# Two mixing layers, a gated feed-forward and a top-two eight-expert layer

A Trainium2 kernel in Tile, and a series of changes to it. Each change is traced through the code, then its result is given.

The kernel runs two mixing layers with a gated feed-forward between them, then routes 256 latent tokens to two of eight experts and normalises the sum in `x2t`. In the expert part each pair in `steps` names an expert rank and one of seven column chunks: `up_big` or `up_small` fills `pj` banks, the result is turned through a `pp` bank, and one step later `lower` accumulates it. `close` weighs a finished accumulator by `m5` into a tile of tag `a` and queues it in `jobs`; `scatter` splits one job into the single slot of tag `y`, and `spill` adds it to `x2t` through the one-hot tiles in `back`. Expert weights come through `feeder`, which loads pieces in `plan` order and splits those of the big ranks, using two rings of slots. Tile supplies the semaphores and the slot waits, and `strict[0]` keeps ACT, DVE, PE and SP in program order through the step loop.

## The inputs

The reference program's inputs, by name, type and shape:

~~~text
x: float32 [1, 256, 1024]
c: float32 [1, 1024]
ctx: float32 [1, 256, 1024]
c_ctx: float32 [1024]
w_mod: float32 [2, 1024, 6144]
b_mod: float32 [2, 6144]
norm1_g: float32 [2, 1024]
norm2_g: float32 [2, 1024]
w_in: float32 [2, 1024, 4128]
gla_gate_w2: float32 [2, 2, 16, 256]
gla_gate_b: float32 [2, 2, 256]
gla_norm_g: float32 [2, 128]
hgrn_norm_g: float32 [2, 128]
hgrn_lb: float32 [2, 2, 512]
w_out: float32 [2, 1024, 1024]
ffn_w1: float32 [1, 1024, 2816]
ffn_w3: float32 [1, 1024, 2816]
ffn_w2: float32 [1, 2816, 1024]
moe_router: float32 [1, 1024, 8]
moe_w1: float32 [1, 8, 1024, 3584]
moe_w3: float32 [1, 8, 1024, 3584]
moe_w2: float32 [1, 8, 3584, 1024]
final_norm_g: float32 [1024]
~~~

## The kernel

This version passes the check below. Parts that the changes do not touch are left out, as marked.

~~~python
from contextlib import ExitStack
import concourse.bass as bass
from concourse import mybir
from concourse.bass import ds
F32 = mybir.dt.float32
F32R = mybir.dt.float32r
BF16 = mybir.dt.bfloat16
I32 = mybir.dt.int32
U8 = mybir.dt.uint8
AF = mybir.ActivationFunctionType
ALU = mybir.AluOpType
AX = mybir.AxisListType
PSUM = bass.MemoryType.PSUM
D, T, KT = 1024, 256, 8
W, R = 64, 4
NE, DE = 8, 3584
EPS = 1e-6
FT = 22
GROUPS = ((0, 8), (8, 16), (16, 22))
LAT, CTX, ALL = slice(0, 256), slice(256, 512), slice(0, 512)
SL = (LAT, CTX)
V_BMOD, V_N1, V_N2, V_GB, V_GLAG, V_HGG, V_LB, V_C, NV = 0, 96, 112, 128, 136, 138, 140, 156, 172
C_ID, C_ONE, C_TRI, C_IOTA, C_IOTH, C_EL, NC_ = 0, 128, 256, 384, 512, 640, 704
NBIG = 5
NPRE = 9
AHEAD = 2
EARLY = 1
def body(ctx, tc, I, out, dbg=None):
# ... lines 29 to 31 left out
        def __init__(self, engine):
            self.engine = engine
        def __getattr__(self, name):
            fn = getattr(self.engine, name)
            def call(*args, **kw):
                ins = fn(*args, **kw)
                return tc.keep_in_program_order(ins) if strict[0] else ins
            return call
    ACT, DVE, PE, SP = Queue(nc.scalar), Queue(nc.vector), Queue(nc.tensor), Queue(nc.sync)
    POOL = nc.gpsimd
    def pool(name, bufs=1, space=None, stack=ctx, side=None):
        kw = {} if space is None else {"space": space}
        if side:
            kw.update(side=side, reuse_waits="tile")
        return stack.enter_context(tc.tile_pool(name=name, bufs=bufs, **kw))
    cst = pool("cst")
# ... lines 48 to 51 left out
    def sb(p, shape, dt, tag, bufs=None):
        uid[0] += 1
        kw = {} if bufs is None else {"bufs": bufs}
        return p.tile(shape, dt, name=f"{tag}_{uid[0]}", tag=tag, **kw)
    BANKS = {"pj": 4, "pp": 2, "po": 2}
    def bank(tag):
        uid[0] += 1
        return ps.tile([128, 512], F32, name=f"{tag}_{uid[0]}", tag=tag, bufs=BANKS[tag])
    def mm(o, a, b, start, stop):
        return PE.matmul(o, a, b, start=start, stop=stop)
    def mm3(o, a, b, start, stop):
        (ah, al), (bh, bl) = a, b
        mm(o, ah, bh, start, False)
        mm(o, ah, bl, False, False)
        mm(o, al, bh, False, stop)
    def split(hi, lo, src):
        return ACT.activation(hi, src, AF.Copy), DVE.tensor_sub(lo, src, hi.bitcast(F32))
    raw_ring = {"n": 0, "pools": [(raws, 2)]}
    spl_ring = {"n": 0, "pools": [(spl, 3)]}
    def turn_of(ring):
        i = ring["n"] % sum(n for _, n in ring["pools"])
        ring["n"] += 1
        for p, n in ring["pools"]:
            if i < n:
                return p
            i -= n
    def chunk(src, a, b):
        w = sb(turn_of(raw_ring), [128, a, b], F32, "w")
        if src is not None:
            SP.dma_start(w, src)
        return w
    plan, emitted, taken, limit, ahead = [], [], [0], [None], [AHEAD]
    def emit(src, a, b, whole=False):
        w = chunk(src() if callable(src) else src, a, b)
        m = (a + 1) // 2
# ... lines 87 to 96 left out
    def feed():
        for item in plan:
            yield from emit(*item)
    feeder = feed()
    def weights(a, b, src=None):
# ... lines 102 to 105 left out
        else:
            for _ in emit(src, a, b):
                taken[0] += 1
        def at(k, c=slice(0, b)):
            i = first + k // m
            n = i + ahead[0]
            if limit[0] is not None:
                n = max(i, min(n, limit[0]))
            while src is None and len(emitted) <= n and next(feeder, 0) is None:
                pass
            return tuple(x[:, k % m, c] for x in emitted[i])
# ... lines 117 to 128 left out
    def view(t, off, dims):
        return bass.AP(t.tensor, t.offset + off, [list(t.ap[0])] + [list(d) for d in dims])
    def rsqrt(p, src, shape, width):
        v, y, t = (sb(p, shape, F32, n, 2) for n in ("rqv", "rqy", "rqt"))
        DVE.tensor_scalar(v, src, -0.5 / width, -0.5 * EPS, op0=ALU.mult, op1=ALU.add)
        DVE.tensor_scalar(y.bitcast(I32), v.bitcast(I32), -0.5, 519526879.0, op0=ALU.mult, op1=ALU.add)
        for _ in range(3):
            DVE.tensor_mul(t, y, y)
            DVE.tensor_mul(t, t, v)
            DVE.scalar_tensor_tensor(y, t, 1.5, y, op0=ALU.add, op1=ALU.mult)
        return y
# ... lines 140 to 156 left out
    def expert(n, r, c):
        if r == 0:
            return I[n][0, c]
        return I[n][ds(chosen[r], 1), c].rearrange("o p a b -> p (o a) b")
# ... lines 161 to 167 left out
    vec = cst.tile([128, NV], F32, name="vec")
    con = cst.tile([128, NC_], F32, name="con")
    hst = ExitStack()
    ph1 = pool("ph1", 1, stack=hst)
    xT = ph1.tile([128, KT, 512], F32, name="xT")
    msk = ph1.tile([128, 5, 32], I32, name="msk")
    gw2 = ph1.tile([32, 2, 2, 256], F32, name="gw2")
    cbc = ph1.tile([128, 2, D], F32, name="cbc")
    junk = ph1.tile([128, D], BF16, name="junk")
# ... lines 177 to 181 left out
    quarter = cst.tile([128, 128], F32, name="quarter")
    DVE.tensor_reduce(quarter[:, 0:1], ident.rearrange("p (g c) -> p c g", c=32)[:, 0:1], axis=AX.X, op=ALU.add)
    DVE.tensor_copy(quarter[:, 1:128], quarter[:, 0:1].to_broadcast([128, 127]))
    eps = cst.tile([128, 1], F32, name="eps")
    one = cst.tile([128, 1], F32, name="one")
    epsh = cst.tile([128, 1], F32, name="epsh")
# ... lines 188 to 190 left out
    mods = {(l, s): cst.tile([128, 48], F32, name=f"mod{l}{s}") for l in range(2) for s in range(2)}
    def bias_mods(l, s, a, b):
        m = mods[l, s][:, a:b]
        DVE.tensor_add(m, m, vec[:, V_BMOD + 48 * l + a:V_BMOD + 48 * l + b])
    def mod_tile(p, l, j, w=None):
        if w is None:
            w = sb(p, [128, D], F32, "wm", 2)
            SP.dma_start(w, I["wmod"][l, j])
        for s in ((0, 1) if (l == 0 or j < 16) else (0,)):
            DVE.scalar_tensor_tensor(junk, w, 1.0, cbc[:, s], op0=ALU.mult, op1=ALU.mult,
                                     accum_out=mods[l, s][:, j:j + 1])
            if j % 8 == 7:
                bias_mods(l, s, j - 7, j + 1)
    def mod(l, s, i):
        return mods[l, s][:, 8 * i:8 * i + 8]
    def rsqrt_act(p, src, shape, width):
        v, y, t = (sb(p, shape, F32, n, 1) for n in ("rsv", "rsy", "rst"))
        ACT.activation(y, src, AF.Abs_reciprocal_sqrt, bias=eps[0:shape[0]], scale=1.0 / width)
        ACT.activation(v, src, AF.Identity, bias=epsh[0:shape[0]], scale=-0.5 / width)
        DVE.tensor_mul(t, y, y)
        DVE.tensor_mul(t, t, v)
        DVE.scalar_tensor_tensor(y, t, 1.5, y, op0=ALU.add, op1=ALU.mult)
        return y
# ... lines 214 to 229 left out
    def gain(p, l, s, which):
        g = vec[:, (V_N1 if which == 0 else V_N2) + 8 * l:][:, 0:8]
        amp = sb(p, [128, 8], F32, "amp", 2)
        DVE.scalar_tensor_tensor(amp, mod(l, s, 3 * which + 1), 1.0, g, op0=ALU.add, op1=ALU.mult)
        return amp
# ... lines 235 to 246 left out
    def norm(*args):
        for _ in norm_pieces(*args):
            pass
    hp = pool("hp", 1, stack=hst)
    hT = hp.tile([128, KT, 512], F32R, name="hh"), hp.tile([128, KT, 512], F32R, name="hl")
# ... lines 252 to 254 left out
    ccol = p0.tile([128, KT, 32], F32, name="ccol")
    sel = p0.tile([128, 2], F32, name="sel")
# ... lines 257 to 259 left out
    DVE.tensor_reduce(sel, ident.rearrange("p (g c) -> p c g", c=32)[:, 0:2], axis=AX.X, op=ALU.add)
    def start_weights(src, n, own=False):
        raw = sb(p0, [128, KT, n], F32, "raw", 1) if own else chunk(src, KT, n)
        if own:
            SP.dma_start(raw, src)
        m = 1024 // n
        def parts():
            r = []
            for k in range(0, KT, m):
                p = p0 if n == 256 and not own else turn_of(spl_ring)
                h, l = (sb(p, [128, m, n], F32R, t, 2 if p is p0 else None) for t in ("wh", "wl"))
                split(h, l, raw[:, k:k + m])
                r.append((h, l))
            return lambda k, c: tuple(t[:, k % m, c] for t in r[k // m])
        return parts
    def load_group(g):
        r = []
        for h in range(2):
            r.append(sb(p0, [128, 4, 512], F32, "wg", 4))
            SP.dma_start(r[h], I["wgroup"][g, h])
        return r
    def gemv(wg):
        b = bank("pp")
        for k in range(KT):
            c = slice(32 * (k % 4), 32 * (k % 4) + 32)
            mm(b[c], ccol[:, k], wg[k // 4][:, k % 4], k < 4, k >= 4)
        mrow = sb(p0, [128, 512], F32, "mrow", 1)
        ACT.activation(mrow, b, AF.Copy)
        return mrow
    def columns(mrow):
        b = bank("pp")
        for j in range(4):
            mm(b[:, 2 * j:2 * j + 2], mrow[:, 128 * j:128 * j + 128], sel, True, True)
        return b
    ga = [sb(p0, [128, 8], F32, f"ga{s}", 1) for s in range(2)]
    def heads_in(g, b):
        def pick(t):
            return t[:, 2 * g:2 * g + 16].rearrange("p (i j) -> p i j", i=2)[:, :, 0:2]
# ... lines 298 to 311 left out
    def scale_in(k):
        for s in (1, 0):
            DVE.tensor_mul(scaled[s][:, k:k + 2], xT[:, k:k + 2, SL[s]], rms[s][:, None, :].to_broadcast([128, 2, T]))
    def project(which, ks):
        for i in which:
            w, c, b = heads[i]
            for k in ks:
                mm3(b, w(k, c), (hT[0][:, k], hT[1][:, k]), k == 0, k == KT - 1)
    lbt = ph1.tile([128, 2, 8], F32, name="lbt")
    lbm = ph1.tile([128, 2, 8], F32, name="lbm")
    omlb = ph1.tile([128, 2, 8], F32, name="omlb")
    lv = vec[:, V_LB:V_LB + 16].rearrange("p (l c) -> p l c", l=2)
    lmx = ph1.tile([128, 8], F32, name="lmx")
    lsm = ph1.tile([128, 8], F32, name="lsm")
# ... lines 326 to 339 left out
    def add_heads(w, n):
        w = w()
        heads.extend((w, slice(128 * j, 128 * j + 128), bank("po" if n == 128 else "pj")) for j in range(n // 128))
# ... lines 343 to 392 left out
    def grid(ap):
        return ap.rearrange("p (w r) -> p r w", r=R)
    def lin(ap):
        return ap.rearrange("p (r w) -> p r w", r=R)
    def mix(l, hT, rp, fill, heads):
# ... lines 398 to 401 left out
        def proj(c, toks, order=None):
            bs = linear(weights(KT, 256), KT, toks, hT, order)
            fill()
            return bs
        def parts(dst, src, n):
            r = [(lin(dst[:, LAT]), grid(src[:, LAT]))]
            if n > 256:
                r.append((dst[:, CTX], src[:, CTX]))
            return r
        def values(perm, cs, between=None):
# ... lines 412 to 426 left out
            return v
        def rows(i, nh):
            return slice(128 // nh * i, 128 // nh * (i + 1))
        def recur(heads, perm, q0, kd, K, F, v, gcol):
            nh = len(heads)
            Q = sb(rp, [128, 2, 512], F32, "Q", 1)
# ... lines 433 to 436 left out
            def keys(fn):
                if nh == 1:
                    kpad.reverse()
                    fn(kpad[0], slice(0, 128))
                    return kpad[0:1]
                for i in range(nh):
                    fn(kpad[i], rows(i, nh))
                return kpad
            def scores(kc, query, i, w, flip=0):
                b = bank("pp")
                for tt in range(nt):
                    for g in range(0, 128, w):
                        c = 128 * tt + g
                        mm(b[g:g + w, w * tt:w * tt + w], kc[:, c:c + w], query(c ^ flip, w), True, True)
                return b[:, 0:w * nt].rearrange("p (t c) -> p t c", c=w)
            def diag(kc, r):
                ACT.activation(kc[r, 0:nq], kd[r, 0:nq], AF.Copy)
# ... lines 454 to 457 left out
            for lev in range(8):
                B = 1 << lev
                L = 512 // B
                def cut(kc, r):
                    n = nq // (2 * B)
                    ACT.activation(view(kc[r], 0, [(2 * B, n), (B, 2), (1, B)]),
                                   view(K[r], 512, [(2 * B, n), (B - 512, 2), (1, B)]), AF.Copy)
                kc = keys(cut)
                def query(c, w):
                    if B < 64:
                        return view(Q, c, [(2 * B, w // (2 * B)), (512 + B, 2), (1, B)])
                    return Q[:, (c // B) % 2, c:c + w]
# ... lines 470 to 488 left out
                def upd(y, off, step, lo, hi, t0, tstep):
                    n0, n = lo // (2 * B), (hi - lo) // (2 * B)
                    y = view(y, off + lo, [(2 * B, n), (step, 2), (1, B)])
                    t = view(tf, t0 + 2 * n0, [(2, n), (tstep, 2), (0, B)])
                    DVE.tensor_mul(y, y, t)
# ... lines 494 to 516 left out
            S = spad
# ... lines 518 to 581 left out
        for u, b in enumerate(bk):
            K = sb(rp, [128, 2, 512], F32, "K", 2)
# ... lines 584 to 588 left out
        for u, b in enumerate(heads[3:5] if heads else proj(1, (qt, qt))):
            q0 = sb(rp, [128, 512], F32, "q0", 2)
            for o, i_ in parts(q0, b, nq):
                ACT.activation(o, i_, AF.Copy, scale=0.125)
            qs.append(q0)
        hp_ = sb(rp, [128, 2, KT, T], F32R, "mixT", 1)
        for i in range(2):
            src = hT[i][:, :, LAT].bitcast(F32).rearrange("p k (w r) -> p k r w", r=R)
            dst = hp_[:, i].rearrange("p k (r w) -> p k r w", r=R)
            for k in range(KT):
                if i == 0:
                    ACT.activation(dst[:, k], src[:, k], AF.Copy)
                else:
                    POOL.tensor_copy(dst[:, k], src[:, k])
        fgs = []
        v = values((hp_[:, 0], hp_[:, 1]), (2, 3), lambda: fgs.extend(gla_forget()))
        mixT = sb(rp, [128, KT, 512], F32, "mixT", 1)
        glag = vec[:, V_GLAG + l:V_GLAG + l + 1]
        hgg = vec[:, V_HGG + l:V_HGG + l + 1]
        for u in range(2):
            K = ks[u]
            kd = sb(rp, [128, 512], F32, "kd", 1)
            DVE.tensor_add(kd[:, 0:nq], K[:, 0, 0:nq], K[:, 1, 0:nq])
            recur([2 * u, 2 * u + 1], True, qs[u], kd, K, fgs[u], v, glag)
        v = values(None, (4, 5))
        qs = []
        for h in range(4):
            F = sb(rp, [128, 2, 512], F32, "F", 2)
            K = sb(rp, [128, 2, 512], F32, "K", 2)
            for d_, b in enumerate(proj((6, 8, 9, 11)[h], (ALL, ALL))):
                f, k_ = F[:, 1 - d_], K[:, 1 - d_]
                i_ = 4 * d_ + h
                ACT.activation(f, b, AF.Sigmoid)
                ACT.activation(k_, b, AF.Sigmoid, scale=-1.0)
                ACT.activation(f, f, AF.Identity, scale=omlb[:, l, i_:i_ + 1], bias=lbm[:, l, i_:i_ + 1])
                ACT.activation(k_, k_, AF.Copy, scale=omlb[:, l, i_:i_ + 1])
            kd = sb(rp, [128, 512], F32, "kd", 1)
            DVE.tensor_add(kd[:, 0:nq], K[:, 0, 0:nq], K[:, 1, 0:nq])
            if h % 2 == 0:
                for b in proj((7, None, 10)[h], (qt, qt)):
                    q0 = sb(rp, [128, 512], F32, "q0", 2)
                    ACT.activation(q0[:, 0:nq], b[:, 0:nq], AF.Sigmoid)
                    DVE.tensor_mul(q0[:, 0:nq], q0[:, 0:nq], b[:, 0:nq])
                    qs.append(q0)
            recur([4 + h], False, qs[h], kd, K, F, v, hgg)
        for c in range(4):
            for j, b in enumerate(proj(12 + c, (qt, qt))):
                g = sb(rp, [128, 512], F32, "q0", 2)
                ACT.activation(g[:, 0:nq], b[:, 0:nq], AF.Silu)
# ... lines 638 to 640 left out
    def residual(l, i, dtile, b, s):
        DVE.scalar_tensor_tensor(xT[:, dtile, SL[s]], b[:, SL[s]], mod(l, s, i)[:, dtile:dtile + 1],
                                 xT[:, dtile, SL[s]], op0=ALU.mult, op1=ALU.add)
    def mix_layer(l):
        with ExitStack() as st:
            rp = pool(f"rp{l}", 1, stack=st, side="right")
            todo = list(range(16, 40)) if l == 0 else []
            def fill():
                if todo:
                    mod_tile(rp, 0, todo.pop(0))
            mixT = mix(l, hT, rp, fill, heads if l == 0 else None)
            while todo:
                fill()
            if dbg:
# ... lines 655 to 658 left out
    def w_out(l, s, then=None):
        for c in range(4):
            wt = weights(KT, 256)
            for j, b in enumerate(linear(wt, KT, (SL[s],) * 2, hT)):
                residual(l, 2, 2 * c + j, b, s)
            if then:
                then(c)
    def ffn_up(fp, f, f0, aT, order):
        b1 = linear(weights(KT, 256), KT, (ALL,) * 2, hT, order)
        b3 = linear(weights(KT, 256), KT, (ALL,) * 2, hT, order)
        for j in range(2):
            a = sb(fp, [128, 512], F32, "a", 2)
            ACT.activation(a, b1[j], AF.Silu)
            DVE.tensor_mul(a, a, b3[j])
            split(aT[0][:, f - f0 + j], aT[1][:, f - f0 + j], a)
    def ffn_down(g, ss, aT, fill):
        nf = GROUPS[g][1] - GROUPS[g][0]
        tok = ALL if len(ss) == 2 else SL[ss[0]]
        for c in range(4):
            w2 = weights(nf, 256)
            for j, b in enumerate(linear(w2, nf, (tok,) * 2, aT)):
                for s in ss:
                    residual(0, 5, 2 * c + j, b, s)
            fill(3)
    mix_layer(0)
    with ExitStack() as st:
        p = pool("n0", 1, stack=st, side="right")
        w_out(0, 1)
        pieces = norm_pieces(p, 0, 1, 1, hT)
        w_out(0, 0, lambda c: [next(pieces, 0) for _ in range(3)])
        norm(p, 0, 0, 1, hT)
    if dbg:
        dbg("x0a", xT)
    with ExitStack() as st:
        fp = pool("fp", 1, stack=st, side="right")
        todo = [(0, j) for j in range(40, 48)] + [(1, j) for j in range(48)]
        def fill(n):
            for _ in range(n):
                if todo:
                    mod_tile(fp, *todo.pop(0))
        for g, (f0, f1) in enumerate(GROUPS):
            aT = (sb(fp, [128, 8, 512], F32R, "ah", 2), sb(fp, [128, 8, 512], F32R, "al", 2))
            for f in range(f0, f1, 2):
                ffn_up(fp, f, f0, aT, (CTX, LAT) if f == 0 else None)
                fill(3)
            if f1 < FT:
                ffn_down(g, (1, 0), aT, fill)
        p = pool("n1", 1, stack=st, side="right")
        ffn_down(g, (1,), aT, fill)
        pieces = norm_pieces(p, 1, 1, 0, hT)
        ffn_down(g, (0,), aT, lambda n: [next(pieces, 0) for _ in range(3)])
        norm(p, 1, 0, 0, hT)
    if dbg:
        dbg("x0b", xT)
    mix_layer(1)
    xp = pool("xp", 1, side="right")
    pre = pool("pre", NPRE, side="right")
    spx = pool("spx", 1, side="right")
    x2t = xp.tile([128, 2, D], F32, name="x2t")
    m5 = xp.tile([128, D], F32, name="m5")
    rt = xp.tile([128, KT, NE], F32, name="rt")
    rta = xp.tile([128, KT, NE], F32, name="rta")
    amp = xp.tile([128, KT], F32, name="amp")
    L = xp.tile([128, 2, NE], F32, name="L")
    lb = xp.tile([128, NE], F32, name="lb")
    lbd = xp.tile([8, NE], F32, name="lbd")
    blT = xp.tile([8, T], F32, name="blT")
    ssq = xp.tile([128, 2, 4], F32, name="ssq")
    ss = xp.tile([128, 2], F32, name="ss2")
    bins = xp.tile([128, 2, 128], BF16, name="bins")
# ... lines 729 to 732 left out
    POOL.tensor_copy(bins, con[:, C_ONE:C_ONE + 256].rearrange("p (a c) -> p a c", a=2))
    b = bank("pp")
    for k in range(KT):
        mm(b[0:8, 0:1], rt[:, k], shift[:, k:k + 1], k == 0, k == KT - 1)
    DVE.tensor_mul(lbd, ident[0:8, 0:8], b[0:8, 0:1].to_broadcast([8, 8]))
    mm(b[:, 8:16], ones[0:8, :], lbd, True, True)
    DVE.tensor_copy(lb, b[:, 8:16])
    for k in range(KT):
        ACT.activation(m5[:, 128 * k:128 * k + 128], ident, AF.Copy, scale=mod(1, 0, 5)[:, k:k + 1])
    bl = bank("pp")
    def to_tokens(c):
        b = bank("po")
        for tt in range(2):
            for i in range(2):
                PE.transpose(b[:, 256 * tt + 128 * i:256 * tt + 128 * i + 128],
                             xT[:, 2 * c + i, 128 * tt:128 * tt + 128], ident)
        for k in (2 * c, 2 * c + 1):
            mm(bl[0:8, 0:T], rta[:, k], xT[:, k, LAT], k == 0, k == KT - 1)
        if c == 3:
            tc.keep_in_program_order(ACT.preload_act_table_set("abs_reciprocal_sqrt_and_small"))
        for tt in range(2):
            ACT.activation(junk[:, 0:256], b[:, 256 * tt:256 * tt + 256], AF.Square, accum_out=ssq[:, tt, c:c + 1])
        ACT.activation(x2t[:, :, 256 * c:256 * c + 256], b.rearrange("p (t c) -> p t c", t=2), AF.Copy)
    limit[0] = taken[0] + 8 + EARLY - 1
    w_out(1, 0, to_tokens)
    if dbg:
        dbg("x1a", xT)
    DVE.tensor_copy(blT, bl[0:8, 0:T])
    b = bank("pp")
    for tt in range(2):
        turned = PE.transpose(b[:, 8 * tt:8 * tt + 8], blT[:, 128 * tt:128 * tt + 128], ident[0:8, 0:8])
    DVE.tensor_reduce(ss, ssq, axis=AX.X, op=ALU.add)
    r2 = rsqrt_act(xp, ss, [128, 2], D)
    for tt in range(2):
        DVE.scalar_tensor_tensor(L[:, tt], b[:, 8 * tt:8 * tt + 8], r2[:, tt:tt + 1], lb, op0=ALU.mult, op1=ALU.add)
    with tc.issue_after(turned.ins):
        for k4 in range(2):
            b = bank("pj")
            for i in range(4):
                mm(b[:, 128 * i:128 * i + 128], ones, m5[:, 512 * k4 + 128 * i:512 * k4 + 128 * i + 128], True, True)
            ACT.activation(m5[:, 512 * k4:512 * k4 + 512], b, AF.Copy)
    hst.close()
    mp = pool("mp", 1, side="left")
    late = pool("late", 1, side="left")
    raw_ring.update(n=0, pools=[(raws, 2), (pre, NPRE), (late, 1)])
    spl_ring.update(n=0, pools=[(spl, 3), (spx, 1)])
    gt = mp.tile([128, 2, NE, NE], F32, name="gt")
    eq = mp.tile([128, 2, NE, NE], F32, name="eq")
    mask = mp.tile([128, 2, NE], BF16, name="mask")
    ex = mp.tile([128, 2, NE], F32, name="ex")
    sm = mp.tile([128, 2], F32, name="sm")
    posm = mp.tile([128, 2, NE], F32, name="posm")
    gates = mp.tile([128, 2, NE], F32, name="gates")
    sh4 = [128, 2, NE, NE]
    tri8 = con[:, C_EL:C_EL + 64].rearrange("p (a b) -> p a b", a=8)
    inner, outer = L[:, :, None, :].to_broadcast(sh4), L[:, :, :, None].to_broadcast(sh4)
    DVE.tensor_tensor(gt, inner, outer, op=ALU.is_gt)
    DVE.tensor_tensor(eq, inner, outer, op=ALU.is_equal)
    DVE.tensor_mul(eq, eq, tri8[:, None].to_broadcast(sh4))
    DVE.tensor_add(gt, gt, eq)
    rank = mp.tile([128, 2, NE], F32, name="rank")
    DVE.tensor_reduce(rank, gt, axis=AX.X, op=ALU.add)
    DVE.tensor_scalar(mask, rank, 1.5, None, op0=ALU.is_lt)
    b = bank("pp")
    tri, unit = bins[:, 1], bins[:, 0]
    mm(b[:, 0:8], tri, mask[:, 0], True, True)
    mm(b[:, 8:16], unit, mask[:, 0], True, False)
    mm(b[:, 8:16], tri, mask[:, 1], False, True)
    mm(b[:, 16:24], unit, mask[:, 0], True, False)
    mm(b[:, 16:24], unit, mask[:, 1], False, True)
    counts = b[:, 16:24]
    DVE.scalar_tensor_tensor(posm, b[:, 0:16].rearrange("p (t e) -> p t e", t=2), 1.0, mask, op0=ALU.add, op1=ALU.mult)
    placed = DVE.tensor_scalar(posm, posm, -1.0, None, op0=ALU.add)
    def onehot(pos, widths):
        P = sb(mp, [128, 2, 256], F32R, "P", 1)
        o = 0
        for i, w in enumerate(widths):
            iota = C_IOTA if w == 128 else C_IOTH
            DVE.tensor_tensor(P[:, :, o:o + 128], con[:, None, iota:iota + 128].to_broadcast([128, 2, 128]),
                              pos[i].to_broadcast([128, 2, 128]), op=ALU.is_equal)
            o += 128
        return P
    def spread(P, o, tag):
        PT = sb(mp, [128, T], F32R, tag, 2)
        b = bank("pp")
        for tt in range(2):
            PE.transpose(b[:, 128 * tt:128 * tt + 128], P[:, tt, o:o + 128].bitcast(F32), ident)
        ACT.activation(PT, b[:, 0:256], AF.Copy)
        return PT
    xgs, hot, back = {}, {}, {}
    hot[0] = onehot([posm[:, :, 0:1]], [128])
    htk = (mp.tile([128, 2, D], F32R, name="htkh"), mp.tile([128, 2, D], F32R, name="htkl"))
    with tc.issue_after(placed.ins):
        for q in range(4):
            c = slice(256 * q, 256 * q + 256)
            for tt in range(2):
                ACT.activation(htk[0][:, tt, c], x2t[:, tt, c], AF.Copy, scale=r2[:, tt:tt + 1])
                DVE.scalar_tensor_tensor(htk[1][:, tt, c], x2t[:, tt, c], r2[:, tt:tt + 1], htk[0][:, tt, c].bitcast(F32),
                                         op0=ALU.mult, op1=ALU.subtract)
    def big_tiles():
        return sb(mp, [128, KT, 128], F32R, "xgh", 2), sb(mp, [128, KT, 128], F32R, "xgl", 2)
    def small_tile():
        return sb(mp, [128, KT, 64], F32, "xgs", 2)
    def gather(dst, k0, P, dve=0):
        n = 128 + (64 if len(dst) == 2 else 0)
        b = bank("pp").rearrange("p (a c) -> p a c", a=2)[:, :, 0:n]
        for a in range(2):
            k = k0 + a
            for i in range(2):
                for tt in range(2):
                    mm(b[:, a], htk[i][:, tt, 128 * k:128 * k + 128], P[:, tt, 0:n], i + tt == 0, i + tt == 2)
        t = sb(mp, [128, 2, 128], F32, "g", 1)
        for a in range(2):
# ... lines 846 to 848 left out
            else:
                ACT.activation(t[:, a], b[:, a, 0:128], AF.Identity, scale=amp[:, k:k + 1], bias=shift[:, k:k + 1])
            if len(dst) == 2:
                ACT.activation(dst[1][:, k], b[:, a, 128:192], AF.Identity, scale=amp[:, k:k + 1], bias=shift[:, k:k + 1])
        return split(dst[0][0][:, k0:k0 + 2], dst[0][1][:, k0:k0 + 2], t)
# ... lines 854 to 856 left out
    limit[0] = None
    with tc.issue_after(placed.ins):
        for _ in range(3):
            next(feeder, 0)
    cnt = mp.tile([128, NE], F32, name="cnt")
    key = mp.tile([128, NE], F32, name="key")
    cmp_ = mp.tile([128, NE, NE], F32, name="cmp")
    place = mp.tile([128, NE, NE], F32, name="place")
    rk = mp.tile([128, NE], F32, name="rk")
    cap = mp.tile([128, NE], F32, name="cap")
    most = mp.tile([128, 1], F32, name="most")
    mosti = mp.tile([128, 1], I32, name="mosti")
    who = mp.tile([128, NE], F32, name="who")
    whoi = mp.tile([128, NE], I32, name="whoi")
    posr = mp.tile([128, 2, NE], F32, name="posr")
    posx = mp.tile([128, 2, NE], F32, name="posx")
    gater = mp.tile([128, 2, NE], F32, name="gater")
    seq = con[:, C_IOTA:C_IOTA + NE]
    sq8 = [128, NE, NE]
    def by_rank(dst, src):
        DVE.tensor_mul(gt, src[:, :, None, :].to_broadcast(sh4), place[:, None].to_broadcast(sh4))
        DVE.tensor_reduce(dst, gt, axis=AX.X, op=ALU.add)
    def order_experts():
        DVE.tensor_copy(cnt, counts)
        DVE.scalar_tensor_tensor(key, cnt, 8.0, seq, op0=ALU.mult, op1=ALU.subtract)
# ... lines 882 to 888 left out
        by_rank(posr, posm)
        DVE.tensor_scalar(cap, rk, NBIG - 0.5, 64.0, op0=ALU.is_lt, op1=ALU.mult)
        DVE.tensor_scalar(cap, cap, 64.0, None, op0=ALU.add)
        DVE.tensor_sub(posx, posm, cap[:, None, :].to_broadcast([128, 2, NE]))
        DVE.tensor_sub(cnt, cnt, cap)
        DVE.tensor_reduce(most, cnt, axis=AX.X, op=ALU.max)
        DVE.tensor_scalar(most, most, 128.0, None, op0=ALU.add)
        DVE.tensor_copy(mosti, most)
        for r in range(1, NE):
            chosen[r] = nc.values_load(whoi[0:1, r:r + 1], engines=(mybir.EngineType.SP,), min_val=0, max_val=NE - 1)
    def route():
        DVE.tensor_reduce(sm, L, axis=AX.X, op=ALU.max)
        DVE.tensor_sub(ex, L, sm[:, :, None].to_broadcast([128, 2, NE]))
        ACT.activation(ex, ex, AF.Exp)
        DVE.tensor_mul(ex, ex, mask)
        DVE.tensor_reduce(sm, ex, axis=AX.X, op=ALU.add)
        DVE.reciprocal(sm, sm)
        DVE.tensor_mul(gates, ex, sm[:, :, None].to_broadcast([128, 2, NE]))
        by_rank(gater, gates)
    def up_big(ws, xg):
        hs = [bank("pj") for _ in range(2)]
        for k in range(KT):
            for m in range(2):
                wt = tuple(t[:, 512 * m:512 * m + 512] for t in ws(k))
                mm3(hs[m], (xg[0][:, k], xg[1][:, k]), wt, k == 0, k == KT - 1)
        a = sb(mp, [128, 512], F32, "a", 3)
        ACT.activation(a, hs[0], AF.Silu)
        DVE.tensor_mul(a, a, hs[1])
        return a
    def up_small(ws, xg):
        b = bank("pj")
        for k in range(KT):
            w, = ws(k)
            w = w.rearrange("p (m j c) -> p j m c", m=2, j=2)
            for j in range(2):
                mm(b[64 * j:64 * j + 64], xg[:, k], w[:, j], k == 0, k == KT - 1)
        a = sb(mp, [128, 512], F32, "a", 3)[:, 0:256]
        ACT.activation(a, b[:, 0:256], AF.Silu)
        DVE.tensor_mul(a, a, b[:, 256:512])
        return a
    def turn_big(a):
        b = bank("pp")
        for f in range(4):
            PE.transpose(b[:, 128 * f:128 * f + 128], a[:, 128 * f:128 * f + 128], ident)
        aT = sb(mp, [128, 4, 128], F32R, "aTh", 1), sb(mp, [128, 4, 128], F32R, "aTl", 1)
        split(aT[0], aT[1], b.rearrange("p (a c) -> p a c", a=4))
        return aT
    def turn_small(a):
        b = bank("pp")
        for i in range(2):
            PE.transpose(b[:, 128 * i:128 * i + 128], a[:, 128 * i:128 * i + 128], ident)
        aT = sb(mp, [128, 2, 128], F32, "aT", 1)
        ACT.activation(aT, b[:, 0:256].rearrange("p (a c) -> p a c", a=2), AF.Copy)
        return aT
    def down_big(ws, c, aT, ys, split_last=False):
        order = [(f, i) for f in range(4) for i in range(2)]
        if split_last:
            order.sort(key=lambda t: t[1])
        for f, i in order:
            wt = tuple(t[:, 512 * i:512 * i + 512] for t in ws(f))
            mm3(ys[i], (aT[0][:, f], aT[1][:, f]), wt, c == 0 and f == 0, c == 6 and f == 3)
    def down_small(ws, c, aT, ys):
        for f in range(4):
            w, = ws(f)
            for i in range(2):
                mm(ys[64 * i:64 * i + 64], aT[:, f % 2, 64 * (f // 2):64 * (f // 2) + 64], w[:, 512 * i:512 * i + 512],
                   c == 0 and f == 0, c == 6 and f == 3)
    def weigh(b, cuts):
        t = sb(mp, [128, 512], F32, "a", 3)
        for rows, i in cuts:
            DVE.tensor_mul(t[rows], b[rows], m5[rows, 512 * i:512 * i + 512])
        return t
    def halves(t):
        y = sb(mp, [128, 2, 512], F32R, "y", 1)
        split(y[:, 0], y[:, 1], t)
        return y
    def spill(y, rows, pt, gate, i):
        o = slice(512 * i, 512 * i + 512)
        for tt in range(2):
            t = pt[rows, 128 * tt:128 * tt + 128]
            b = bank("pp")
            mm(b, t, y[rows, 0], True, False)
            mm(b, t, y[rows, 1], False, True)
            DVE.scalar_tensor_tensor(x2t[:, tt, o], b, gate(tt), x2t[:, tt, o], op0=ALU.mult, op1=ALU.add)
    every = slice(0, 128)
    half = [slice(0, 64), slice(64, 128)]
    def gate_of(r):
        return lambda tt: gater[:, tt, r:r + 1]
    def members(g):
        return [g] + ([g + NBIG - 1] if 0 < g < NE - NBIG + 1 else [])
    def open_group(g):
        if len(members(g)) == 2:
            hot[g] = onehot([posr[:, :, g:g + 1], posr[:, :, g + NBIG - 1:g + NBIG]], [128, 64])
            xgs[g], xgs[g + NBIG - 1] = big_tiles(), small_tile()
        else:
            hot[g] = onehot([posr[:, :, g:g + 1]], [128])
            xgs[g] = big_tiles()
    def gather_group(g, k):
        gather([xgs[r] for r in members(g)], k, hot[g])
    def back_group(g):
        for i, r in enumerate(members(g)):
            back[r] = spread(hot[g], 128 * i, ("PTa", "PTb")[i])
    fs = mp.tile([128, 2, 2], F32, name="fs")
    fr = mp.tile([128, 2], F32, name="fr")
    def finish_out():
        z = sb(raws, [128, 2, D], F32, "w")
        tc.keep_in_program_order(ACT.preload_act_table_set("abs_reciprocal_sqrt_and_small"))
        for i in range(2):
            o = slice(512 * i, 512 * i + 512)
            for tt in range(2):
                ACT.activation(sb(mp, [128, 512], F32, "a", 3), x2t[:, tt, o], AF.Square, accum_out=fs[:, i, tt:tt + 1])
                DVE.tensor_mul(z[:, tt, o], x2t[:, tt, o], gf[:, o])
        DVE.tensor_add(fr, fs[:, 0], fs[:, 1])
        r = rsqrt_act(mp, fr, [128, 2], D)
        for tt in range(2):
            if tt == 0:
                DVE.tensor_scalar(z[:, tt], z[:, tt], r[:, tt:tt + 1], None, op0=ALU.mult)
            else:
                ACT.activation(z[:, tt], z[:, tt], AF.Copy, scale=r[:, tt:tt + 1])
            SP.dma_start(out[128 * tt:128 * tt + 128], z[:, tt])
    def held(fn, *args):
        with tc.issue_after(gathered[0].ins), tc.issue_after(gathered[1].ins):
            fn(*args)
    def taken_pieces(n):
        first = taken[0]
        taken[0] += n
        def at(k):
            i = first + k
            while (len(emitted) <= i or sum(len(x) == 2 for x in emitted[i + 1:]) < 3) and next(feeder, 0) is None:
                pass
            return tuple(x[:, 0] for x in emitted[i])
        return at
    before, after = {}, {}
    def at_step(table, n, f):
        table.setdefault(n, []).append(f)
    at_step(before, 0, order_experts)
    at_step(after, 0, lambda: back_group(0))
    at_step(before, 1, route)
    n = -4
    for g in range(1, NBIG):
        free = [(g - 2, 6)] + ([(NBIG + g - 3, 6)] if 3 <= g < NE - NBIG + 1 else [])
        n = max([n + 5] + [1 + steps.index(t) for t in free if t[0] >= 0])
        assert all(n + 4 <= steps.index((r, 0)) for r in members(g)), (g, n)
        at_step(before, n, lambda g=g: open_group(g))
        for k in range(0, KT, 2):
            at_step(after, n + k // 4 if g == 1 else n + k // 2, lambda g=g, k=k: gather_group(g, k))
        at_step(after, n + 4, lambda g=g: back_group(g))
    acc, jobs = {}, []
    def close(r):
        if r < NBIG:
            for i in range(2):
                jobs.append((r, weigh(acc[r][i], [(every, i)]), [(every, i)]))
        else:
            jobs.append((r, weigh(acc[r], [(half[i], i) for i in range(2)]), [(half[i], i) for i in range(2)]))
    def scatter():
        if not jobs:
            return lambda: None
        r, t, cuts = jobs.pop(0)
        y = halves(t)
        def rest():
            for rows, i in cuts:
                spill(y, rows, back[r], gate_of(r), i)
        return rest
    def lower(r, c, aT, final=False):
        if c == 0:
            acc[r] = [bank("po") for i in range(2)] if r < NBIG else bank("pj")
        if r < NBIG:
            down_big(taken_pieces(4), c, aT, acc[r], final)
        else:
            down_small(taken_pieces(4), c, aT, acc[r])
        if c == 6:
            close(r)
    strict[0] = True
    prev = None
    for n, (r, c) in enumerate(steps):
        if n == len(steps) - 6:
            gf = sb(mp, [128, KT, 128], F32R, "xgh", 2).rearrange("p a b -> p (a b)").bitcast(F32)
            SP.dma_start(gf, I["fg"].partition_broadcast(128))
        rest = scatter()
        a = (up_big if r < NBIG else up_small)(taken_pieces(KT), xgs[r])
        for f in before.pop(n, []):
            f()
        if prev is not None:
            lower(*prev)
        prev = (r, c, (turn_big if r < NBIG else turn_small)(a))
        rest()
        for f in after.pop(n, []):
            f()
    lower(*prev, True)
    while jobs:
        scatter()()
    assert not before and not after
    strict[0] = False
    finish_out()
    rv = nc.values_load(mosti[0:1, 0:1], min_val=0, max_val=256)
    with tc.If(rv > 128):
        with tc.For_i(0, NE, 1) as e:
            pe = sb(mp, [128, 2, 1], F32, "pe", 1)
            ge = sb(mp, [128, 2, 1], F32, "ge", 1)
            for tt in range(2):
                DVE.tensor_copy(pe[:, tt], posx[:, tt, ds(e, 1)])
                DVE.tensor_copy(ge[:, tt], gates[:, tt, ds(e, 1)])
            P = onehot([pe], [128])
            xg = big_tiles()
            for k in range(0, KT, 2):
                gather((xg,), k, P)
            PT = spread(P, 0, "PTa")
            def dyn(n, c):
                return I[n][ds(e, 1), c].rearrange("o p a b -> p (o a) b")
            def fetch(n, first, tiles):
                at = [weights(2, D, dyn(n, first + j)) for j in range(tiles)]
                return lambda k: tuple(x for x in at[k // 2](k % 2))
            ys = [bank("po") for i in range(2)]
            for c in range(7):
                a = up_big(fetch("mw13", 4 * c, 4), xg)
                down_big(fetch("mw2", 2 * c, 2), c, turn_big(a), ys)
            for i in range(2):
                spill(halves(weigh(ys[i], [(every, i)])), every, PT, lambda tt: ge[:, tt], i)
        finish_out()
def pack(x):
    import numpy as np
    def f(n):
        return np.asarray(x[n])
    def cols(w, n):
        k, m = w.shape
        return w.reshape(k // 128, 128, m // n, n).transpose(2, 1, 0, 3)
    def colvec(v):
        return v.reshape(-1, 128).T
    def tokT(a):
        return a.T.reshape(KT, 128, T).transpose(1, 0, 2)
    A = {}
    lat = f("x").reshape(R, W, D).transpose(1, 0, 2).reshape(T, D)
    A["xT"], A["ctxT"] = tokT(lat), tokT(f("ctx").reshape(T, D))
    A["c"], A["c_ctx"] = f("c").reshape(D), f("c_ctx").reshape(D)
    wm = f("w_mod")
    A["wmod"] = wm.transpose(0, 2, 1).reshape(2, 48, 128, D)
# ... lines 1125 to 1134 left out
    con = [np.eye(128), np.ones((128, 128)), i[:, None] < i[None, :], np.tile(i, (128, 1)), np.tile(i % 64, (128, 1)),
           np.tile((np.arange(8)[None, :] < np.arange(8)[:, None]).reshape(1, 64), (128, 1))]
    masks = []
    i = i % 32
    for B in (1, 2, 4, 8, 16):
        masks.append((i[:, None] // (2 * B) == i[None, :32] // (2 * B)) & (i[:, None] // B != i[None, :32] // B))
    A["masks"] = np.stack(masks, axis=1).astype(np.int32)
    A["consts"] = np.concatenate(con, axis=1).astype(np.float32)
# ... lines 1143 to 1148 left out
    for l in range(2):
        w = f("w_in")[l]
        g = np.zeros((D, 128), np.float32)
        g[:, 0:32] = w[:, 1536:1568]
        gr.append(cols(g, 128)[0])
        blocks = [w[:, 256:512], w[:, 0:256], w[:, 512:1024], w[:, 3104:3616]]
        def tile(o, h):
            return w[:, o + 128 * h:o + 128 * h + 128]
        def forget(h):
            return [tile(2080, h), tile(2592, h)]
        blocks += forget(0) + [tile(1568, 0), tile(1568, 1)] + forget(1)
        blocks += forget(2) + [tile(1568, 2), tile(1568, 3)] + forget(3)
        blocks += [w[:, 1024:1536], w[:, 3616:4128]]
        win.append(cols(np.concatenate(blocks, axis=1), 256))
    A["win"], A["wgr"] = np.stack(win), np.stack(gr)
    A["wout"] = np.stack([cols(f("w_out")[l], 256) for l in range(2)])
    A["fw1"], A["fw3"] = cols(f("ffn_w1")[0], 256), cols(f("ffn_w3")[0], 256)
    for g, (f0, f1) in enumerate(GROUPS):
        A[f"fw2_{g}"] = cols(f("ffn_w2")[0][128 * f0:128 * f1], 256)
    A["router"] = f("moe_router")[0].reshape(KT, 128, NE).transpose(1, 0, 2)
# ... lines 1169 to 1173 left out
def kernel(**inputs):
# ... lines 1175 to 1178 left out
    A = pack(inputs)
    nc = bacc.Bacc("TRN2", target_bir_lowering=False, num_devices=1)
    I = {k: nc.dram_tensor(f"in_{k}", v.shape, mybir.dt.from_np(v.dtype), kind="ExternalInput").ap() for k, v in A.items()}
    out = nc.dram_tensor("out_0", (T, D), F32, kind="ExternalOutput").ap()
    with tile.TileContext(nc) as tc:
        with ExitStack() as ctx:
            body(ctx, tc, I, out)
    r = run_bass_kernel_spmd(nc, [{f"in_{k}": v for k, v in A.items()}], core_ids=[0])
# ... lines 1187 to 1189 left out
~~~

## The check

Each version is built for the chip and then run in the instruction-level simulator with its race detector on. The run must end, and the outputs must be finite and agree with the reference within bounds. A version can fail by a data race (a PSUM bank conflict among them), a semaphore race, a deadlock, NaN or inf, wrong values, a read of memory that it has not written, or a refusal by the build. The simulator fills memory that was never written with NaN and refuses most reads of bytes that still belong to an earlier tile. Tile gives a tile its slot at its first write; tiles of one tag take their slots in the order in which the code first writes them, while other ready work may be reordered; a deadlock over slots is found when the kernel is built.

## Change 1, to the kernel above

~~~diff
--- before.py
+++ after.py
@@ -1068,6 +1068,7 @@
         a = (up_big if r < NBIG else up_small)(taken_pieces(KT), xgs[r])
         for f in before.pop(n, []):
             f()
+        rest = scatter()
         if prev is not None:
             lower(*prev)
         prev = (r, c, (turn_big if r < NBIG else turn_small)(a))
~~~

The change adds a second `rest = scatter()` in the step loop, after the `before` functions and ahead of `lower`, while the first call at the top of the step stays. Two things are to be checked: whether the single slot of tag `y` is released before each `halves` call writes it, and whether every job popped from `jobs` has its returned `rest` run, so that its `spill` reaches `x2t`.

`halves` takes the one slot of tag `y`, and `split` fills it: ACT writes the high half, DVE reads that and writes the low half. Nothing else reads the first call's tile, and both instructions stand before the second call's in queues kept in program order. The slot is released, the second `halves` writes it, and `rest()` spills that tile before the next step's first call. The slot holds.

`lower` runs at most once per step, and `close` appends two jobs for `r < NBIG` and one otherwise. At the next step the first `scatter()` pops the oldest job and returns its closure; the second call rebinds `rest` before that closure has run. A big rank loses `i = 0` and keeps `i = 1`. A small rank loses its only job, and the second call returns `lambda: None`.

Only jobs that the last step's `lower` leaves in `jobs`, or that the `lower` after the loop adds, reach `scatter()()`, so at most two ranks arrive whole. For every other rank `x2t` lacks columns 0 to 511, or all columns if the rank is small, and `finish_out` normalises that incomplete sum into wrong values.

Verdict: it gives wrong values.

Result: the version gave wrong values.

~~~text
output 0 (1, 256, 1024): relative error 7.492e-02 (under 2e-2 is asked for); farthest at (0, 38, 372): 0.275075227022171 for 1.339294672012329
~~~

## Change 2, to the kernel above

This one passes the check and is taken as given; a later change starts from it.

~~~diff
--- before.py
+++ after.py
@@ -953,13 +953,11 @@
             for i in range(2):
                 mm(ys[64 * i:64 * i + 64], aT[:, f % 2, 64 * (f // 2):64 * (f // 2) + 64], w[:, 512 * i:512 * i + 512],
                    c == 0 and f == 0, c == 6 and f == 3)
-    def weigh(b, cuts):
+    def finish(b, cuts):
+        y = sb(mp, [128, 2, 512], F32R, "y", 1)
         t = sb(mp, [128, 512], F32, "a", 3)
         for rows, i in cuts:
             DVE.tensor_mul(t[rows], b[rows], m5[rows, 512 * i:512 * i + 512])
-        return t
-    def halves(t):
-        y = sb(mp, [128, 2, 512], F32R, "y", 1)
         split(y[:, 0], y[:, 1], t)
         return y
     def spill(y, rows, pt, gate, i):
@@ -970,8 +968,9 @@
             mm(b, t, y[rows, 0], True, False)
             mm(b, t, y[rows, 1], False, True)
             DVE.scalar_tensor_tensor(x2t[:, tt, o], b, gate(tt), x2t[:, tt, o], op0=ALU.mult, op1=ALU.add)
-    every = slice(0, 128)
-    half = [slice(0, 64), slice(64, 128)]
+    def scatter_big(ys, pt, gate, i):
+        rows = slice(0, 128)
+        spill(finish(ys[i], [(rows, i)]), rows, pt, gate, i)
     def gate_of(r):
         return lambda tt: gater[:, tt, r:r + 1]
     def members(g):
@@ -1018,37 +1017,26 @@
                 pass
             return tuple(x[:, 0] for x in emitted[i])
         return at
-    before, after = {}, {}
-    def at_step(table, n, f):
-        table.setdefault(n, []).append(f)
-    at_step(before, 0, order_experts)
-    at_step(after, 0, lambda: back_group(0))
-    at_step(before, 1, route)
-    n = -4
+    held(order_experts)
+    side = [lambda: held(route), lambda: back_group(0)]
     for g in range(1, NBIG):
-        free = [(g - 2, 6)] + ([(NBIG + g - 3, 6)] if 3 <= g < NE - NBIG + 1 else [])
-        n = max([n + 5] + [1 + steps.index(t) for t in free if t[0] >= 0])
-        assert all(n + 4 <= steps.index((r, 0)) for r in members(g)), (g, n)
-        at_step(before, n, lambda g=g: open_group(g))
-        for k in range(0, KT, 2):
-            at_step(after, n + k // 4 if g == 1 else n + k // 2, lambda g=g, k=k: gather_group(g, k))
-        at_step(after, n + 4, lambda g=g: back_group(g))
-    acc, jobs = {}, []
+        side += [lambda g=g: open_group(g)]
+        side += [lambda g=g, k=k: gather_group(g, k) for k in range(0, KT, 2)]
+        side += [lambda g=g: back_group(g)]
+        if g < NBIG - 1:
+            side += [None] * 12
+    urgent = []
+    acc = {}
     def close(r):
         if r < NBIG:
             for i in range(2):
-                jobs.append((r, weigh(acc[r][i], [(every, i)]), [(every, i)]))
+                urgent.append(lambda i=i: scatter_big(acc[r], back[r], gate_of(r), i))
         else:
-            jobs.append((r, weigh(acc[r], [(half[i], i) for i in range(2)]), [(half[i], i) for i in range(2)]))
-    def scatter():
-        if not jobs:
-            return lambda: None
-        r, t, cuts = jobs.pop(0)
-        y = halves(t)
-        def rest():
-            for rows, i in cuts:
-                spill(y, rows, back[r], gate_of(r), i)
-        return rest
+            def both():
+                half = [slice(0, 64), slice(64, 128)]
+                y = finish(acc[r], [(half[i], i) for i in range(2)])
+                urgent[0:0] = [lambda i=i: spill(y, half[i], back[r], gate_of(r), i) for i in range(2)]
+            urgent.append(both)
     def lower(r, c, aT, final=False):
         if c == 0:
             acc[r] = [bank("po") for i in range(2)] if r < NBIG else bank("pj")
@@ -1058,27 +1046,26 @@
             down_small(taken_pieces(4), c, aT, acc[r])
         if c == 6:
             close(r)
-    strict[0] = True
     prev = None
+    gf = None
     for n, (r, c) in enumerate(steps):
         if n == len(steps) - 6:
             gf = sb(mp, [128, KT, 128], F32R, "xgh", 2).rearrange("p a b -> p (a b)").bitcast(F32)
             SP.dma_start(gf, I["fg"].partition_broadcast(128))
-        rest = scatter()
         a = (up_big if r < NBIG else up_small)(taken_pieces(KT), xgs[r])
-        for f in before.pop(n, []):
-            f()
         if prev is not None:
             lower(*prev)
         prev = (r, c, (turn_big if r < NBIG else turn_small)(a))
-        rest()
-        for f in after.pop(n, []):
-            f()
+        for _ in range(2):
+            if urgent:
+                urgent.pop(0)()
+            elif side:
+                f = side.pop(0)
+                if f:
+                    f()
     lower(*prev, True)
-    while jobs:
-        scatter()()
-    assert not before and not after
-    strict[0] = False
+    while urgent:
+        urgent.pop(0)()
     finish_out()
     rv = nc.values_load(mosti[0:1, 0:1], min_val=0, max_val=256)
     with tc.If(rv > 128):
@@ -1103,7 +1090,7 @@
                 a = up_big(fetch("mw13", 4 * c, 4), xg)
                 down_big(fetch("mw2", 2 * c, 2), c, turn_big(a), ys)
             for i in range(2):
-                spill(halves(weigh(ys[i], [(every, i)])), every, PT, lambda tt: ge[:, tt], i)
+                scatter_big(ys, PT, lambda tt: ge[:, tt], i)
         finish_out()
 def pack(x):
     import numpy as np
~~~

## Change 3, on top of change 2

~~~diff
--- before.py
+++ after.py
@@ -1013,7 +1013,8 @@
         taken[0] += n
         def at(k):
             i = first + k
-            while (len(emitted) <= i or sum(len(x) == 2 for x in emitted[i + 1:]) < 3) and next(feeder, 0) is None:
+            m = i + ahead[0]
+            while len(emitted) <= m and next(feeder, 0) is None:
                 pass
             return tuple(x[:, 0] for x in emitted[i])
         return at
~~~

The change makes `taken_pieces` run the feeder until `ahead[0]` pieces past the current one are emitted, in place of counting three two-part pieces beyond it. Two things are to be checked: whether each piece is emitted in `plan` order before the matmul that reads it, and whether the slots of `raw_ring` and `spl_ring` that emitted pieces need are freed by work that does not wait on those pieces.

`feed` walks `plan` in order, and `taken[0] += n` gives each call eight or four consecutive indices. With `AHEAD = 2`, `at(k)` runs `next(feeder, 0)` until `len(emitted)` exceeds `i + 2` or the exhausted feeder returns 0. So `emitted[i]` exists, and its load is traced, before the matmul that receives it. `held(order_experts)` stands ahead of the step loop, so `chosen[r]` is set for the pieces fetched inside it.

`spl_ring` has 3 + 1 slots and `raw_ring` 2 + 9 + 1. Inside the loop piece p is emitted when piece p − 2 is asked for. The up and down functions finish one index before the next, so all matmuls on piece p − 3 and earlier are already traced. The split slot it needs was last held, if by any, by a piece at least four back, the raw slot by a chunk twelve back or, just after `raw_ring` is reset, by one already split; their readers need nothing of p.

Only `split_last` returns to earlier pieces. It is set for the last `lower`, whose rank is small, so `down_small` runs, which takes no `split_last`. No wait closes a circle.

Verdict: it passes the check.

Result: the version passed the check.

## Change 4, to the kernel above

~~~diff
--- before.py
+++ after.py
@@ -755,22 +755,27 @@
         ACT.activation(x2t[:, :, 256 * c:256 * c + 256], b.rearrange("p (t c) -> p t c", t=2), AF.Copy)
     limit[0] = taken[0] + 8 + EARLY - 1
     w_out(1, 0, to_tokens)
+    strict[0] = True
     if dbg:
         dbg("x1a", xT)
     DVE.tensor_copy(blT, bl[0:8, 0:T])
     b = bank("pp")
     for tt in range(2):
-        turned = PE.transpose(b[:, 8 * tt:8 * tt + 8], blT[:, 128 * tt:128 * tt + 128], ident[0:8, 0:8])
+        PE.transpose(b[:, 8 * tt:8 * tt + 8], blT[:, 128 * tt:128 * tt + 128], ident[0:8, 0:8])
+    rows5 = [bank("pj") for _ in range(2)]
+    spare = bank("pj")
+    def idle(n):
+        for _ in range(n):
+            mm(spare[:, 0:128], ident, ident, True, True)
+    def spread5(h, i):
+        mm(rows5[h][:, 128 * i:128 * i + 128], ones, m5[:, 512 * h + 128 * i:512 * h + 128 * i + 128], True, True)
+    for h in range(2):
+        for i in range(4):
+            spread5(h, i)
     DVE.tensor_reduce(ss, ssq, axis=AX.X, op=ALU.add)
     r2 = rsqrt_act(xp, ss, [128, 2], D)
     for tt in range(2):
         DVE.scalar_tensor_tensor(L[:, tt], b[:, 8 * tt:8 * tt + 8], r2[:, tt:tt + 1], lb, op0=ALU.mult, op1=ALU.add)
-    with tc.issue_after(turned.ins):
-        for k4 in range(2):
-            b = bank("pj")
-            for i in range(4):
-                mm(b[:, 128 * i:128 * i + 128], ones, m5[:, 512 * k4 + 128 * i:512 * k4 + 128 * i + 128], True, True)
-            ACT.activation(m5[:, 512 * k4:512 * k4 + 512], b, AF.Copy)
     hst.close()
     mp = pool("mp", 1, side="left")
     late = pool("late", 1, side="left")
~~~

The change turns `strict[0]` on right after `w_out(1, 0, to_tokens)`, and replaces the `m5` loop under `issue_after` with matmuls into two `rows5` banks, adding a `spare` bank and an `idle` helper. Two things are to be checked: whether every engine can advance in program order from that point, and whether `m5` holds the modulation row spread over all partitions when `weigh` reads it.

After `w_out(1, 0, to_tokens)` DVE copies `blT`, PE transposes it into `b`, eight `spread5` matmuls read `m5`, which ACT filled above, and `rsqrt_act` and the `L` line follow. Each waits on instructions traced above it. `rows5` takes two of the four `pj` banks and has no reader, so they are free after their matmuls. `idle` is never called, so `spare` is never written and takes no slot. Program order stops no engine here.

`m5` gets `ident` with `scale=mod(1, 0, 5)[:, k:k + 1]`, one value per partition. In each block of 128 columns, partition p therefore holds a value in column p and zeros elsewhere. The removed loop multiplied those blocks by `ones`, which puts the modulation row on all 128 partitions, and copied the bank into `m5`. `spread5` leaves that product in `rows5`, and no line copies it back.

`weigh` multiplies by `m5[rows, 512 * i:512 * i + 512]`, so each partition keeps 4 of 512 columns and zeroes 508. `spill` adds these nearly empty expert outputs to `x2t`, and the output is wrong.

Verdict: it gives wrong values.

Result: the version gave wrong values.

~~~text
output 0 (1, 256, 1024): relative error 1.046e-01 (under 2e-2 is asked for); farthest at (0, 26, 460): -0.15933583676815033 for 0.9455931186676025
~~~
